# A change to a kernel

A Trainium2 kernel in raw Bass. Each change is traced through the code before it is run; then its result is given, and at the end why.

## The inputs

From the reference program:

~~~python
D_MODEL = 1024
BATCH = 1
SEQ = 2048
DEPTH = 1
DEC_BATCH = 1
DEC_SEQ = 256
PAST_LEN = 128
CONV_WIDTH = 512
CONV_GROUPS = 8
CONV_K = 3
DN_HEADS = 4
DN_DK = 128
DN_DV = 128
DN_QK = DN_HEADS * DN_DK
DN_V = DN_HEADS * DN_DV
DN_CONV_K = 3
DN_CHUNK = 64
MIX_WIDTH = CONV_WIDTH + DN_V
PROJ_WIDTH = 3 * CONV_WIDTH + 2 * DN_QK + DN_V + DN_V + 4 * DN_HEADS
N_GROUPS = 4
EXPERTS_PER_GROUP = 8
N_EXPERTS = N_GROUPS * EXPERTS_PER_GROUP
TOP_K = 2
EXPERT_FF = 512
MOE_BLOCK = 128
EPS = 1e-6
kernel_name = 'hymba_conv_gdn_hmoe_encoder'
_drawn_inputs = setup_inputs
def setup_inputs(seed: int = 0) -> dict:
    key = jax.random.key(seed)
    ks = jax.random.split(key, 24)
    f32 = jnp.float32
    nrm = lambda k, shape, scale: jax.random.normal(k, shape, f32) * scale
    gain = lambda k, shape: 1.0 + 0.02 * jax.random.normal(k, shape, f32)
    dt = jnp.exp(jax.random.uniform(ks[8], (DEPTH, 2, DN_HEADS), f32,
                                    math.log(1e-3), math.log(0.1)))
    return {
        'x_prompt': jax.random.normal(ks[0], (BATCH, SEQ, D_MODEL), f32),
        'x_sample': jax.random.normal(ks[1], (DEC_BATCH, DEC_SEQ, D_MODEL), f32),
        'norm1_g': gain(ks[2], (DEPTH, D_MODEL)),
        'w_in': nrm(ks[3], (DEPTH, D_MODEL, PROJ_WIDTH), D_MODEL ** -0.5),
        'conv_a_w': nrm(ks[4], (DEPTH, CONV_K, CONV_WIDTH), CONV_K ** -0.5),
        'conv_a_norm_g': gain(ks[5], (DEPTH, CONV_WIDTH)),
        'dn_conv_w': nrm(ks[6], (DEPTH, DN_CONV_K, 2 * DN_QK + DN_V), DN_CONV_K ** -0.5),
        'dn_a_log': jnp.log(jax.random.uniform(ks[7], (DEPTH, 2, DN_HEADS), f32, 1.0, 16.0)),
        'dn_dt_bias': dt + jnp.log(-jnp.expm1(-dt)),
        'dn_norm_g': gain(ks[9], (DEPTH, DN_DV)),
        'w_o': nrm(ks[10], (DEPTH, MIX_WIDTH, D_MODEL), MIX_WIDTH ** -0.5),
        'norm2_g': gain(ks[11], (DEPTH, D_MODEL)),
        'router_group_w': nrm(ks[12], (DEPTH, D_MODEL, N_GROUPS), D_MODEL ** -0.5),
        'router_group_b': nrm(ks[13], (DEPTH, N_GROUPS), 0.01),
        'router_expert_w': nrm(ks[14], (DEPTH, D_MODEL, N_EXPERTS), D_MODEL ** -0.5),
        'router_expert_b': nrm(ks[15], (DEPTH, N_EXPERTS), 0.01),
        'w1': nrm(ks[16], (DEPTH, N_EXPERTS, D_MODEL, EXPERT_FF), D_MODEL ** -0.5),
        'w3': nrm(ks[17], (DEPTH, N_EXPERTS, D_MODEL, EXPERT_FF), D_MODEL ** -0.5),
        'w2': nrm(ks[18], (DEPTH, N_EXPERTS, EXPERT_FF, D_MODEL), EXPERT_FF ** -0.5),
        'final_norm_g': gain(ks[19], (D_MODEL,)),
    }
def setup_inputs(seed=0):
    import zlib
    import numpy as np
    out = dict(_drawn_inputs(seed))
    spreads = {}
    factors = {'dn_norm_g': 3.724,
     'router_group_b': 15.959,
     'router_expert_b': 18.223,
     'final_norm_g': 8.059,
     'conv_a_norm_g': 4.562,
     'norm2_g': 3.559}
    for name, (base, spread) in spreads.items():
        noise = np.random.default_rng([zlib.crc32(name.encode()), seed]).standard_normal(out[name].shape)
        drawn = base * np.exp(spread * noise) if base else spread * noise
        out[name] = __import__('jax').numpy.asarray(drawn.astype(out[name].dtype))
    for name, factor in factors.items():
        out[name] = (out[name] * factor).astype(out[name].dtype)
    return out
~~~

## The kernel

This version passes the check below. Parts that the changes do not touch are left out, as marked.

~~~python
from contextlib import ExitStack
import numpy as np
import concourse.bass as bass
from concourse import mybir
F32 = mybir.dt.float32
F32R = mybir.dt.float32r
I32 = mybir.dt.int32
ALU = mybir.AluOpType
ACT = mybir.ActivationFunctionType
AX = mybir.AxisListType
P = 128
LONG, SHORT = 2048, 256
# ... lines 13 to 17 left out
HEADS = 4
# ... lines 19 to 29 left out
NG, EPG, NE, FF = 4, 8, 32, 512
MAXB = (2 * T + NE * (P - 1)) // P
MAXB += MAXB % 2
LEVELS = 7
BASE = 3
def bcast(ap, n, axis):
    v = ap.unsqueeze(axis)
    shape = list(v.shape)
    shape[axis] = n
    return v.broadcast_to(shape)
# ... lines 40 to 42 left out
    def sb(self, name, shape, dt=F32):
        return self.ctx.enter_context(self.nc.sbuf_tensor(self.phase + name, shape, dt))
# ... lines 45 to 52 left out
def constants(nc, k, dram):
    with ExitStack() as ctx:
        b = Bufs(nc, ctx, "constants_")
        cleared, loaded = b.sem("ident_cleared"), b.sem("gain_loaded")
# ... lines 57 to 137 left out
def normalise(nc, k, dram, hT):
    with ExitStack() as ctx:
        b = Bufs(nc, ctx, "normalise_")
        U = 3
# ... lines 142 to 146 left out
        loaded = [b.sem(f"x_loaded{p}") for p in range(U)]
# ... lines 148 to 189 left out
        def _(dve):
            def scale(p, t):
# ... lines 192 to 213 left out
        def _(pe):
            def turn(p, j, t, banks_used=True):
                pe.wait_ge(scaled, t + 1)
                for h in range(2):
                    if banks_used:
                        pe.wait_ge(copied[1], t * 2 + (h + 1 - 2 * U))
                    for c in range(4):
                        m = pe.transpose(tp[p][h][:, c, :], xn[p][:, (4 * h + c) * P:(4 * h + c + 1) * P], k["ident"][:, :])
                    m.then_inc(turned, 1)
# ... lines 223 to 228 left out
def project(nc, k, dram, hT, feat, ab_rows, lg):
    with ExitStack() as ctx:
# ... lines 231 to 279 left out
        def _(sp):
# ... lines 281 to 286 left out
            def store(j, c, g):
                lo, hi, a, z = CHUNKS[c]
                row = g + {"q": 0, "k": HEADS, "v": 2 * HEADS, "z": 3 * HEADS, "b": 4 * HEADS}[j]
# ... lines 290 to 340 left out
        def _(pool):
            def split(j, g, n):
                s = SLOT[j]
                at, uses = USE[j]
                pool.wait_ge(w_loaded[s], g * (16 * uses) + 16 * (at + 1))
                pool.sem_inc(begun, 1)
                pool.tensor_copy(high[s][:, :, :], whole[s][:, :, :]).then_inc(w_high, 1)
                pool.wait_ge(w_high, n)
                pool.tensor_tensor(low[s][:, :, :], whole[s][:, :, :], high[s][:, :, :].bitcast(F32), ALU.subtract).then_inc(w_split[s], 1)
# ... lines 350 to 435 left out
        def _(act):
            def to_raw(j, c, g):
# ... lines 438 to 445 left out
                act.activation(raw[i % 2][:, at:at + proj], bank[u % 6][:, 0:proj], ACT.Copy).then_inc(free[u % 6], 1)
# ... lines 447 to 474 left out
            def roots(j, c, g):
                cols, n = geometry(c)[3], norm_no(j, c)
                scale, bias = {"b": (1.0 / 64, k["eps"]), "q": (float(P), k["eps128"]), "k": (1.0, k["eps"])}[j]
                act.wait_ge(nready[n % 2], g * (NORMS // 2) + (n // 2 + 1))
                act.wait_ge(normed, g * NORMS + (n + 1))
                act.activation(nrm[:, 0:cols], nbank[n % 2][:, 0:cols], ACT.Sqrt, bias=bias[:, :], scale=scale).then_inc(nfree[n % 2], 1)
# ... lines 481 to 504 left out
            for c in range(NCH):
                act.wait_ge(side_stored[c % 2], 16 * (G * NC // 2 + c // 2 + 1))
                act.wait_ge(ready[c], G * (UNITS // 6) + 1)
                act.activation(side[c % 2][0:16, 0:CH], bank[c][0:16, 0:CH], ACT.Copy).then_inc(ab_set, 1)
        @block.vector
        def _(dve):
# ... lines 511 to 515 left out
            def gate_h(c, g):
# ... lines 517 to 525 left out
                dve.tensor_tensor(raw[i % 2][:, at:at + proj], bank[u % 6][:, 0:proj], side[c % 2][:, 0:proj], ALU.mult).then_inc(free[u % 6], 1)
            def conv(j, c, g):
                i, cols = item(j, c), geometry(c)[3]
                src, dst = raw[i % 2], out[i % 4][:, 0:cols]
                table, row = (k["cw_mix"], g) if j == "b" else (k["cw_qkv"], g + "qkv".index(j) * HEADS)
# ... lines 531 to 533 left out
                dve.tensor_scalar(dst, src[:, 0:cols], w[0], None, ALU.mult).then_inc(chain, 1)
                dve.wait_ge(chain, g * (2 * ITEMS) + (2 * i + 1))
                dve.scalar_tensor_tensor(out=dst, in0=src[:, 1:cols + 1], scalar=w[1], in1=dst, op0=ALU.mult, op1=ALU.add).then_inc(chain, 1)
                dve.wait_ge(chain, g * (2 * ITEMS) + (2 * i + 2))
                dve.scalar_tensor_tensor(out=dst, in0=src[:, 2:cols + 2], scalar=w[2], in1=dst, op0=ALU.mult, op1=ALU.add).then_inc(convolved, 1)
            def gate_b(c, g):
# ... lines 540 to 544 left out
                dve.tensor_tensor(o, bank[u % 6][:, first:first + cols], o, ALU.mult).then_inc(free[u % 6], 1)
            def norm(j, c, g):
# ... lines 547 to 551 left out
                if j == "b":
                    m = dve.scalar_tensor_tensor(out=o, in0=o, scalar=k["cg_mix"][:, bass.ds(g, 1)], in1=r, op0=ALU.mult, op1=ALU.mult)
                else:
                    m = dve.tensor_tensor(o, o, r, ALU.mult)
# ... lines 556 to 570 left out
def decays(nc, k, ab_rows, gates, gc_rows, O):
    with ExitStack() as ctx:
        b = Bufs(nc, ctx, "decays_")
        abT = b.sb("abT", [16, T])
        loaded, rows_stored = b.sem("ab_loaded"), b.sem("gc_rows_stored")
# ... lines 576 to 588 left out
        def _(sp):
            sp.dma_start(abT[:, :], ab_rows).then_inc(loaded, 16)
# ... lines 591 to 598 left out
        def _(pe):
            pe.wait_ge(loaded, 16)
# ... lines 601 to 604 left out
            for d in range(2):
                pe.matmul(pg[d][:, 0], k["tri"][:, d, :], gg[:, d], start=True, stop=True, skip_group_check=True)
                pe.matmul(pg[d][:, 1], k["ones"][:, :].bitcast(F32), gg[:, d], start=False, stop=True, skip_group_check=True).then_inc(sums, 1)
# ... lines 608 to 611 left out
        def _(dve):
# ... lines 613 to 619 left out
            link(dve.tensor_tensor(x[:, :, 0:8], ab[:, :, 0:8], bcast(k["dtb"][:, :], NT, 1), ALU.add))
            link(dve.tensor_scalar(x[:, :, 8:16], ab[:, :, 8:16], -1.0, None, ALU.mult))
            link(dve.scalar_tensor_tensor(out=nx[:, :, :], in0=x[:, :, :], scalar=-1.0, in1=x[:, :, :], op0=ALU.mult, op1=ALU.min))
            dve.wait_ge(ac, 3)
            link(dve.scalar_tensor_tensor(out=x[:, :, :], in0=x[:, :, :], scalar=0.0, in1=lg[:, :, :], op0=ALU.max, op1=ALU.add))
            for d in range(2):
                dve.scalar_tensor_tensor(out=gg[:, d], in0=x[:, :, 4 * d:4 * d + 4], scalar=-1.0,
                                         in1=bcast(rate[:, 4 * d:4 * d + 4], NT, 1), op0=ALU.mult, op1=ALU.mult).then_inc(g_done, 1)
# ... lines 628 to 630 left out
            for d in range(2):
                soft = x[:, :, 8 + 4 * d:12 + 4 * d]
                dve.wait_ge(gc_set, d + 1)
                link(dve.scalar_tensor_tensor(out=gates[:, d, :, 0:4], in0=soft, scalar=-1.0, in1=gc[:, d], op0=ALU.mult, op1=ALU.subtract))
                dve.tensor_tensor(tail[:, d], pg[d][:, 1], gates[:, d, :, 0:4], ALU.add).then_inc(tail_set, 1)
        @block.scalar
        def _(act):
            act.activation(rate[:, :], k["alog"][:, :], ACT.Exp).then_inc(ac, 1)
            act.wait_ge(dv, 3)
            act.activation(ex[:, :, :], nx[:, :, :], ACT.Exp).then_inc(ac, 1)
            act.wait_ge(ac, 2)
            act.activation(lg[:, :, :], ex[:, :, :], ACT.Ln, bias=k["one"][:, :]).then_inc(ac, 1)
            for d in range(2):
                act.wait_ge(gc_turned, d + 1)
                act.activation(rows[:, d, :], pr[d][0:NT * HEADS, :], ACT.Copy).then_inc(rows_set, 1)
            for d in range(2):
                act.wait_ge(tail_set, d + 1)
                act.activation(gates[:, d, :, 4:8], tail[:, d], ACT.Exp)
                act.activation(gates[:, d, :, 8:12], pg[d][:, 1], ACT.Exp)
def delta(nc, k, gates, gc_rows, feat, O):
    with ExitStack() as ctx:
# ... lines 652 to 660 stand in the diff
            v["M"] = b.sb(f"M{d}", [P, LEVELS - BASE - 1, HEADS, P])
            v["blk"] = b.sb(f"blk{d}", [P, HEADS, 8])
            v["A"] = [b.ps(f"prep{d}{n}", [P, HEADS, P]) for n in range(2)]
            v["B"] = [b.ps(f"scan{d}{n}", [P, HEADS, P]) for n in range(2)]
            L.append(v)
        spread = b.sb("spread", [P, 2, HEADS, 8, 8])
        X8, block64 = b.sb("X8", [P, 2 * HEADS, 8]), b.sb("block64", [P, 8, 8])
        sems = ("loaded0 loaded1 row_loaded0 row_loaded1 masked gates_set kk qk kturned vturned eg_set dec_set lt_set near_set blk_set spread_set qkT_set keT_set "
                "qdT_set M_set kdec_set vtok_set R_set T_set far_set R_copied X_ready X_set dR_ready kS_ready rv_set Tv_ready vn_set "
                "o_ready o_added kv_ready S_set").split()
        E = [{n: b.sem(f"{n}{d}") for n in sems} for d in range(2)]
        local_ready, base, begun8 = b.sem("local_ready"), b.sem("base_steps"), b.sem("X8_begun")
        block = ctx.enter_context(nc.Block())
        lanes = [(d, L[d], E[d]) for d in range(2)]
        NL = LEVELS - BASE
        NM = NL - 1
        HALF = ((slice(0, 64), slice(64, P)), (slice(64, P), slice(0, 64)))
        CORNERS = HALF[0]
        local = L[0]["A"][0]
        step8, solved8 = (L[1]["A"][0][:, n, 0:16 * HEADS].rearrange("p (m r) -> p m r", r=8) for n in range(2))
# ... lines 681 to 688 left out
        def more(a):
            return not isinstance(a, int) or a + 1 < NT
        def second(a):
            return not isinstance(a, int) or a >= 2
        def state(c):
            return c + 2 if isinstance(c, int) and c >= LT_TILES else c + 1
        @block.sync
        def _(sp):
            def step(a, c, r):
                if a is None:
                    return
                for d, v, e in lanes:
                    if second(a):
                        sp.wait_ge(e["masked"], a - 1)
                        sp.wait_ge(e["eg_set"], a - 1)
                    sp.dma_start(v["row"][r][:, :, :].rearrange("p h c -> p (h c)"),
                                 gc_rows[d, bass.ds(tile(d, a), 1), :].rearrange("a n -> (a n)").partition_broadcast(P)).then_inc(e[f"row_loaded{r}"], 16)
                for d, v, e in lanes:
                    if second(a):
                        sp.wait_ge(e["qdT_set"], a - 1)
                        sp.wait_ge(e["qk"], a - 1)
                    sp.dma_start(v["in"][r][:, :, :], feat[0:3 * HEADS, :, bass.ds(tile(d, a) * P, P)]
                                 .rearrange("c p t -> p c t")).then_inc(e[f"loaded{r}"], 16)
            run(sp, step)
        @block.gpsimd
        def _(pool):
            def mask_row(a, r):
                for d, v, e in lanes:
                    pool.wait_ge(e[f"row_loaded{r}"], (a - r) * 8 + 16)
# ... lines 718 to 746 stand in the diff
            def take_gates(a):
                for d, v, e in lanes:
                    if a >= 3:
                        act.wait_ge(e["kdec_set"], a - 2)
                        act.wait_ge(e["S_set"], state(a - 3) + 1)
                    act.activation(v["gs"][a % 3][:, :], gates[:, d, bass.ds(tile(d, a), 1), :].rearrange("p a c -> p (a c)"), ACT.Copy).then_inc(e["gates_set"], 1)
            def grow(a, r):
                for d, v, e in lanes:
# ... lines 755 to 769 stand in the diff
                    wait_if_any(act, e["o_ready"], c)
                    act.activation(v["vn"][:, :, :], v["B"][1][:, :, :], ACT.Copy).then_inc(e["vn_set"], 1)
            def step(a, c, r):
                if a is None:
                    new_values(c)
                    return
                for d, v, e in lanes:
                    act.wait_ge(e["kturned"], a + 1)
                    if second(a):
                        act.wait_ge(e["kv_ready"], c)
# ... lines 780 to 793 stand in the diff
                    for d, v, e in lanes:
# ... lines 795 to 813 stand in the diff
            def by_heads(out, lhsT, rhs, start=True, stop=True):
# ... lines 815 to 845 stand in the diff
                pe.wait_ge(E[0]["lt_set"], a + 1)
                pe.matmul(local[:, :, :], k["block8"][:, :], spread[:, :, :, :, :], start=True, stop=True).then_inc(local_ready, 1)
            def inverse(a, l, n):
                for d, v, e in lanes:
                    if n == 0:
                        pe.wait_ge(e["T_set"], a * NL + (l + 1))
# ... lines 852 to 871 stand in the diff
                for d, v, e in which:
                    of = lambda name: lambda h: v[name][r][:, h, :]
                    S, rv, vn = (lambda h, x=x: v[x][:, h, :] for x in ("S", "rv", "vn"))
                    if n == 0:
                        pe.wait_ge(e["S_set"], state(c))
                        wait_if_any(pe, e["o_added"], c)
                        pe.wait_ge(e["keT_set"], c + 1)
                        by_heads(v["B"][0], of("keT"), S).then_inc(e["kS_ready"], 1)
                    elif n == 1:
                        if a is not None:
                            pe.wait_ge(e["vtok_set"], a + 1)
                        pe.wait_ge(e["rv_set"], c + 1)
                        pe.wait_ge(e["R_copied"], c + 1)
                        by_heads(v["B"][1], of("R"), rv).then_inc(e["Tv_ready"], 1)
                    elif n == 2:
                        pe.wait_ge(e["qdT_set"], c + 1)
                        by_heads(v["B"][0], of("qdT"), S, stop=False)
                    elif n == 3:
                        pe.wait_ge(e["vn_set"], c + 1)
                        by_heads(v["B"][1], of("kdec"), vn).then_inc(e["kv_ready"], 1)
                    else:
                        by_heads(v["B"][0], of("qkT"), vn, start=False).then_inc(e["o_ready"], 1)
            def step(a, c, r):
                s = (lambda n, which=lanes: scan(c, 1 - r, n, which, a)) if c is not None else (lambda n, which=lanes: None)
                if a is None:
# ... lines 897 to 916 stand in the diff
            def residual(c, r):
                for d, v, e in lanes:
                    dve.wait_ge(e["vtok_set"], c + 1)
                    dve.wait_ge(e["kS_ready"], c + 1)
                    dve.tensor_tensor(v["rv"][:, :, :], v["vtok"][r][:, :, :], v["B"][0][:, :, :], ALU.subtract).then_inc(e["rv_set"], 1)
            def advance(d, c):
                v, e = L[d], E[d]
                dve.wait_ge(e["kv_ready"], c + 1)
                dve.wait_ge(e["S_set"], state(c))
                for h in range(HEADS):
                    m = dve.scalar_tensor_tensor(out=v["S"][:, h, :], in0=v["S"][:, h, :], scalar=v["gs"][c % 3][:, 8 + h:9 + h],
                                                 in1=v["B"][1][:, h], op0=ALU.mult, op1=ALU.add)
                m.then_inc(e["S_set"], 1)
            def emit(d, c):
                v, e = L[d], E[d]
                dve.wait_ge(e["o_ready"], c + 1)
                wait_if_any(dve, E[1 - d]["o_added"], c)
                out = O[:, bass.ds(tile(d, c), 1), :].rearrange("p a (h c) -> p (a h) c", h=HEADS)
                dve.tensor_tensor(out, v["B"][0][:, :, :], out, ALU.add).then_inc(e["o_added"], 1)
            def clear_state(c):
                for d, v, e in lanes:
                    if c:
                        dve.wait_ge(e["S_set"], c + 1)
# ... lines 940 to 945 stand in the diff
                dve.wait_ge(local_ready, a + 1)
                for j in range(7):
                    w = 7 - j
                    if j:
                        dve.wait_ge(base, a * 15 + 2 * j)
                    dve.tensor_tensor(step8[:, :, 0:w], whole[:, :, j, j + 1:8], bcast(X8[:, :, j], w, 2), ALU.mult).then_inc(base, 1)
                    dve.wait_ge(base, a * 15 + (2 * j + 1))
                    if j == 0:
                        dve.tensor_tensor(X8[:, :, 1:8], unit[:, :, 1:8], step8[:, :, 0:w], ALU.subtract).then_inc(base, 1)
                    else:
                        dve.tensor_tensor(X8[:, :, j + 1:8], X8[:, :, j + 1:8], step8[:, :, 0:w], ALU.subtract).then_inc(base, 1)
                dve.wait_ge(base, a * 15 + 14)
                dve.tensor_copy(solved8[:, :, :], X8[:, :, :]).then_inc(base, 1)
                dve.wait_ge(base, a * 15 + 15)
            def turn(d, v, e, a, l):
                dve.wait_ge(e["R_set"], a * NL + (l + 1))
                if l == NM:
                    near, far = ((0, 32), (96, 64))[d]
                    dve.transpose(v["Tc"][far:far + 32, :, near % 64:near % 64 + 32], v["Rc"][near:near + 32, :, far % 64:far % 64 + 32]).then_inc(e["T_set"], 1)
                    return
                flat = [x.rearrange("p h c -> p (h c)") for x in (v["Tc"][:, :, :], v["Rc"][:, :, :])]
                dve.transpose(*flat).then_inc(e["T_set"], 1)
            def step(a, c, r):
                if a is None:
                    residual(c, 1 - r)
                    for d in range(2):
                        advance(d, c)
                        emit(d, c)
# ... lines 974 to 1022 stand in the diff
    for u in range(3):
        step(u % 2, u)
    with eng.Fori(1, (NT - 2) // 2) as j:
        step(1, j * 2 + 1)
        step(0, j * 2 + 2)
    for u in (NT - 1, NT):
        step(u % 2, u)
def parts_of(u):
    if not isinstance(u, int):
        return True, True, True
    return u < NT, u + 1 < NT, u >= 1
def wait_if_any(eng, sem, value):
    if not isinstance(value, int) or value > 0:
        eng.wait_ge(sem, value)
def output(nc, k, dram, feat, O, lg, x2_rows, xn_rows):
    with ExitStack() as ctx:
        b = Bufs(nc, ctx, "output_")
        (wo,), (wl,) = over(nc, b, ("wo",), [P, KD, D])
# ... lines 1041 to 1052 left out
        names = ("o_squared o_rooted o_inverted on_set on_turned mix_set y_ready x2_set x_squared x_rooted x_inverted "
                 "xn_set x_turned xT_set lg_ready lg_set w_high w_split m_high m_split splits_begun").split()
        e = {n: b.sem("out_" + n) for n in names}
        const = b.sem("out_const")
        loaded = [b.sem(f"out_loaded{p}") for p in range(2)]
# ... lines 1058 to 1066 left out
        def _(sp):
            def load(p, t):
                cols = bass.ds(t * P, P)
                sp.dma_start(mixT[p][:, 0:4, :], feat[16:20, :, cols].rearrange("c p t -> p c t")).then_inc(loaded[p], 16)
                sp.dma_start(z[p][:, :, :], feat[12:16, :, cols].rearrange("c p t -> p c t")).then_inc(loaded[p], 16)
                sp.dma_start(x[p][:, :], dram["x"][cols, :]).then_inc(loaded[p], 16)
# ... lines 1073 to 1104 left out
        def _(act):
            def begin(p, t):
# ... lines 1107 to 1111 left out
                act.activation(rt[p][:, :], ss[p][:, :], ACT.Sqrt, bias=k["eps"][:, :], scale=1.0 / P).then_inc(e["o_rooted"], 1)
            def step(p, u):
                project_, begin_, end_ = parts_of(u)
                t = u - 1
                if end_:
# ... lines 1117 to 1119 left out
                    act.activation(rt2[1 - p][:, :], ss2[1 - p][:, :], ACT.Sqrt, bias=k["eps"][:, :], scale=1.0 / D).then_inc(e["x_rooted"], 1)
                if begin_:
                    begin(1 - p, u + 1)
                if end_:
                    act.wait_ge(e["x_turned"], t + 1)
                    for n in range(2):
                        m = act.activation(xT[1 - p][:, 4 * n:4 * n + 4, :], tX[n][:, :, :], ACT.Copy)
                    m.then_inc(e["xT_set"], 1)
            begin(0, 0)
            for i in range(KD):
                act.wait_ge(wo_in[i], 16)
                act.activation(wh[:, i, :], wo[:, i, :], ACT.Copy).then_inc(e["w_high"], 1)
# ... lines 1132 to 1175 left out
        def _(dve):
            def begin(p, t):
# ... lines 1178 to 1181 left out
                dve.tensor_tensor(on[p][:, :, :], src, bcast(ri[p][:, :], P, 2), ALU.mult).then_inc(e["on_set"], 1)
            def gate(p, t):
                dve.wait_ge(e["on_turned"], t + 1)
                through_slot(dve, loaded[p], t, p, 48)
                dve.scalar_tensor_tensor(out=mixT[p][:, 4:8, :], in0=tA[:, :, :], scalar=dg[:, :], in1=z[p][:, :, :],
                                         op0=ALU.mult, op1=ALU.mult).then_inc(e["mix_set"], 1)
            def step(p, u):
                project_, begin_, end_ = parts_of(u)
                t = u - 1
                if end_:
# ... lines 1192 to 1197 left out
                    dve.scalar_tensor_tensor(out=xn[1 - p][:, :], in0=x2[1 - p][:, :], scalar=ri2[1 - p][:, :], in1=g2[:, :],
                                             op0=ALU.mult, op1=ALU.mult).then_inc(e["xn_set"], 1)
# ... lines 1200 to 1209 left out
                if end_:
                    dve.wait_ge(e["lg_ready"], t + 1)
                    dst = lg[:, bass.ds(t, 1), :].rearrange("p a c -> p (a c)")
                    dve.tensor_tensor(dst, lgp[:, 0:NG + NE], rb[:, :], ALU.add).then_inc(e["lg_set"], 1)
# ... lines 1214 to 1216 left out
            for i in range(KD):
                dve.wait_ge(e["w_high"], i + 1)
                dve.tensor_tensor(wl[:, i, :], wo[:, i, :], wh[:, i, :].bitcast(F32), ALU.subtract).then_inc(e["w_split"], 1)
            software_pipeline(dve, step)
        @block.gpsimd
        def _(pool):
            def split(p, t):
                for half in range(2):
                    ks = slice(4 * half, 4 * half + 4)
                    if half:
                        pool.wait_ge(e["mix_set"], t + 1)
                    else:
                        through_slot(pool, loaded[p], t, p, 48)
                        if not isinstance(t, int) or t >= 2:
                            pool.wait_ge(e["y_ready"], t - 1)
                    pool.sem_inc(e["splits_begun"], 1)
                    pool.tensor_copy(mh[p][:, ks, :], mixT[p][:, ks, :]).then_inc(e["m_high"], 1)
                    pool.wait_ge(e["m_high"], t * 2 + (half + 1))
                    pool.tensor_tensor(ml[p][:, ks, :], mixT[p][:, ks, :], mh[p][:, ks, :].bitcast(F32), ALU.subtract).then_inc(e["m_split"], 1)
# ... lines 1236 to 1240 left out
def route(nc, k, lg, slot_gate, table, idx, dram, m):
    with ExitStack() as ctx:
# ... lines 1243 to 1255 left out
        A = [b.sb(f"A{c}", [P, NT, NG, EPG]) for c in range(2)]
# ... lines 1257 to 1268 left out
        row, blk = ([b.sb(f"slot_{n}{c}", [P, NT]) for c in range(2)] for n in ("row", "block"))
# ... lines 1270 to 1280 left out
        gates_set = b.sem("route_gates_set")
# ... lines 1282 to 1313 left out
        def _(pe):
            pe.wait_ge(ones_set, 2)
            pe.wait_ge(both_set, 2)
            for h, first, last in ((0, 0, H), (1, H, NT + 1)):
                m = pe.matmul(rank[h][:, :, :], lower[:, :], both[:, first:last, :], start=True, stop=False, skip_group_check=True)
                for by in range(1, last):
                    a = max(first, by)
                    m = pe.matmul(rank[h][:, a - first:last - first, :], ones[:, :], both[:, a - by:last - by, :], start=False, stop=by == last - 1,
                                  skip_group_check=True)
# ... lines 1323 to 1417 left out
KQ = KD // 2
# ... lines 1419 to 1444 left out
def experts(nc, k, dram, m, table, idx, slot_gate, xn_rows, x2_rows):
    with ExitStack() as ctx:
        b = Bufs(nc, ctx, "experts_")
        W = {n: (m[n], low, w) for n, low, w in zip(("w1", "w3"), m["lows"], m["whole"])}
# ... lines 1449 to 1495 left out
        def _(dve):
            def split_w13(p, x, j):
                for i, (n, q) in enumerate(PARTS):
                    high, low, loaded = (t[:, p, q * KQ:(q + 1) * KQ, :] for t in W[n])
# ... lines 1500 to 1574 left out
        def _(pe):
            def turn(p, blk):
                pe.wait_ge(gathered, blk * 16 + 16)
                wait_if_any(pe, e["high_set"], blk)
                wait_if_any(pe, e["raw_set"], blk)
                for c in range(KD):
                    m = pe.transpose(tX[c // 4][:, c % 4, :], xg[:, c * P:(c + 1) * P], k["ident"][:, :])
                m.then_inc(e["turned"], 1)
# ... lines 1583 to 1672 left out
def finish(nc, k, dram, x2_rows, y):
    with ExitStack() as ctx:
        b = Bufs(nc, ctx, "finish_")
        U = 9
# ... lines 1677 to 1741 left out
                "lvl": m.sb("lvl", [P, 2, LEVELS - BASE, P]),
# ... lines 1743 to 1805 left out
~~~

## The check

Each version is built for the chip and then run in the instruction-level simulator with its race detector on. The run must end, and the outputs must be finite and agree with the reference within bounds. A version can fail by a data race, a semaphore race, a deadlock, NaN or inf, wrong values, a read of memory that it has not written, or a refusal by the build. The simulator fills memory that was never written with NaN and refuses most reads of bytes that still belong to an earlier tile.

## Change 1, to the kernel above

~~~diff
--- before.py
+++ after.py
@@ -652,9 +652,9 @@
         b = Bufs(nc, ctx, "delta_")
         L = []
         for d in range(2):
-            v = {n: b.sb(f"{n}{d}", [P, HEADS, P]) for n in "masked eg dec lt near rv vn S".split()}
+            v = {n: b.sb(f"{n}{d}", [P, HEADS, P]) for n in "masked eg near rv vn S".split()}
             v.update({n: b.sb(f"{n}{d}", [P, HEADS, 64]) for n in ("Rc", "Tc", "Xc")})
-            for n in "keT qdT kdec vtok qkT R row".split():
+            for n in "keT qdT kdec vtok qkT R row dec lt".split():
                 v[n] = [b.sb(f"{n}{d}_{r}", [P, HEADS, P]) for r in range(2)]
             v["gs"] = [b.sb(f"gs{d}_{r}", [P, 12]) for r in range(3)]
             v["in"] = [b.sb(f"qkv{d}_{r}", [P, 3 * HEADS, P]) for r in range(2)]
@@ -718,29 +718,36 @@
                     wait_if_any(pool, e["dec_set"], a)
                     pool.tensor_tensor(v["masked"][:, :, :], v["row"][r][:, :, :], bcast(k["neg"][:, d, :], HEADS, 1),
                                        ALU.add).then_inc(e["masked"], 1)
+            def nearest(a, r):
+                for d, v, e in lanes:
+                    pool.wait_ge(e["lt_set"], a + 1)
+                    wait_if_any(pool, e["blk_set"], a)
+                    pool.tensor_tensor(v["near"][:, :, :], v["lt"][r][:, :, :], bcast(k["strict8"][:, d, :], HEADS, 1), ALU.mult).then_inc(e["near_set"], 1)
+            def grown(d, a, c, r):
+                v, e = L[d], E[d]
+                pool.wait_ge(e[f"loaded{r}"], (a - r) * 8 + 16)
+                pool.wait_ge(e["eg_set"], a + 1)
+                if second(a):
+                    pool.wait_ge(e["o_ready"], c)
+                pool.tensor_tensor(v["keT"][r][:, :, :], v["in"][r][:, HEADS:2 * HEADS, :], v["eg"][:, :, :], ALU.mult).then_inc(e["keT_set"], 1)
+                pool.tensor_tensor(v["qdT"][r][:, :, :], v["in"][r][:, 0:HEADS, :], v["eg"][:, :, :], ALU.mult).then_inc(e["qdT_set"], 1)
             def step(a, c, r):
                 if a is None:
                     return
-                for d, v, e in lanes:
-                    pool.wait_ge(e["lt_set"], a + 1)
-                    wait_if_any(pool, e["blk_set"], a)
-                    pool.tensor_tensor(v["near"][:, :, :], v["lt"][:, :, :], bcast(k["strict8"][:, d, :], HEADS, 1), ALU.mult).then_inc(e["near_set"], 1)
                 for l in range(NM):
                     for d, v, e in lanes:
                         if l == 0:
                             wait_if_any(pool, e["X_ready"], a * NL)
-                        pool.tensor_tensor(v["M"][:, l], v["lt"][:, :, :], bcast(k["lvl"][:, d, l, :], HEADS, 1),
+                        pool.tensor_tensor(v["M"][:, l], v["lt"][r][:, :, :], bcast(k["lvl"][:, d, l, :], HEADS, 1),
                                            ALU.mult).then_inc(e["M_set"], 1)
                     if l == 0 and more(a):
                         mask_row(a + 1, 1 - r)
-                for d, v, e in lanes:
-                    pool.wait_ge(e[f"loaded{r}"], (a - r) * 8 + 16)
-                    pool.wait_ge(e["eg_set"], a + 1)
-                    if second(a):
-                        pool.wait_ge(e["o_ready"], c)
-                    pool.tensor_tensor(v["keT"][r][:, :, :], v["in"][r][:, HEADS:2 * HEADS, :], v["eg"][:, :, :], ALU.mult).then_inc(e["keT_set"], 1)
-                    pool.tensor_tensor(v["qdT"][r][:, :, :], v["in"][r][:, 0:HEADS, :], v["eg"][:, :, :], ALU.mult).then_inc(e["qdT_set"], 1)
+                grown(0, a, c, r)
+                if more(a):
+                    nearest(a + 1, 1 - r)
+                grown(1, a, c, r)
             mask_row(0, 0)
+            nearest(0, 0)
             run(pool, step)
         @block.scalar
         def _(act):
@@ -755,15 +762,22 @@
                     act.wait_ge(e[f"row_loaded{r}"], (a - r) * 8 + 16)
                     wait_if_any(act, e["qdT_set"], a)
                     act.activation(v["eg"][:, :, :], v["row"][r][:, :, :], ACT.Exp).then_inc(e["eg_set"], 1)
-            def decay(a):
-                for d, v, e in lanes:
-                    act.wait_ge(e["gates_set"], a + 1)
-                    act.wait_ge(e["masked"], a + 1)
-                    wait_if_any(act, e["lt_set"], a)
-                    wait_if_any(act, e["qkT_set"], a)
-                    for h in range(HEADS):
-                        m = act.activation(v["dec"][:, h, :], v["masked"][:, h, :], ACT.Exp, bias=v["gs"][a % 3][:, h:h + 1])
-                    m.then_inc(e["dec_set"], 1)
+            def decay(d, a, r):
+                v, e = L[d], E[d]
+                act.wait_ge(e["gates_set"], a + 1)
+                act.wait_ge(e["masked"], a + 1)
+                if second(a):
+                    act.wait_ge(e["lt_set"], a - 1)
+                    act.wait_ge(e["qkT_set"], a - 1)
+                for h in range(HEADS):
+                    m = act.activation(v["dec"][r][:, h, :], v["masked"][:, h, :], ACT.Exp, bias=v["gs"][a % 3][:, h:h + 1])
+                m.then_inc(e["dec_set"], 1)
+            def values(a, c, r):
+                for d, v, e in lanes:
+                    act.wait_ge(e["vturned"], a + 1)
+                    if second(a):
+                        act.wait_ge(e["rv_set"], c)
+                    act.activation(v["vtok"][r][:, :, :], v["B"][1][:, :, :], ACT.Copy).then_inc(e["vtok_set"], 1)
             def new_values(c):
                 for d, v, e in lanes:
                     act.wait_ge(e["Tv_ready"], c + 1)
@@ -780,14 +794,10 @@
                     for h in range(HEADS):
                         m = act.activation(v["kdec"][r][:, h, :], v["A"][1][:, h], ACT.Copy, scale=v["gs"][a % 3][:, 4 + h:5 + h])
                     m.then_inc(e["kdec_set"], 1)
-                for d, v, e in lanes:
-                    act.wait_ge(e["vturned"], a + 1)
-                    if second(a):
-                        act.wait_ge(e["rv_set"], c)
-                    act.activation(v["vtok"][r][:, :, :], v["B"][1][:, :, :], ACT.Copy).then_inc(e["vtok_set"], 1)
+                grow(a, r)
                 if more(a):
                     take_gates(a + 1)
-                    decay(a + 1)
+                    decay(0, a + 1, 1 - r)
                 if c is not None:
                     new_values(c)
                 for l in range(NL):
@@ -795,19 +805,22 @@
                         act.wait_ge(e["X_ready"], a * NL + (l + 1))
                         late = HALF[d][1] if l == NM else slice(0, P)
                         act.activation(v["Xc"][late, :, :], v["A"][1][late, :, 0:64], ACT.Copy).then_inc(e["X_set"], 1)
+                    if l == 0 and more(a):
+                        decay(1, a + 1, 1 - r)
+                if more(a):
+                    values(a + 1, a, 1 - r)
                 for d, v, e in lanes:
                     early, late = HALF[d]
                     act.wait_ge(e["dR_ready"], a * NL + NL)
-                    act.activation(v["R"][r][early, :, late], v["A"][0][early, :, 0:64], ACT.Copy, scale=-1.0).then_inc(e["far_set"], 1)
+                    act.activation(v["R"][r][early, :, late], v["A"][1][early, :, 64:P], ACT.Copy, scale=-1.0).then_inc(e["far_set"], 1)
                 for d, v, e in lanes:
                     for q in CORNERS:
                         m = act.activation(v["R"][r][q, :, q], v["Rc"][q, :, :], ACT.Copy)
                     m.then_inc(e["R_copied"], 1)
-                if more(a):
-                    grow(a + 1, 1 - r)
             take_gates(0)
-            grow(0, 0)
-            decay(0)
+            for d in range(2):
+                decay(d, 0, 0)
+            values(0, None, 0)
             run(act, step)
         @block.tensor
         def _(pe):
@@ -815,31 +828,39 @@
                 for h in range(HEADS):
                     m = pe.matmul(out[:, h], lhsT(h), rhs(h), start=start and h == 0, stop=stop, skip_group_check=True)
                 return m
-            def by_corners(out, lhsT, rhs):
+            def by_corners(out, o, lhsT, rhs):
                 for h in range(HEADS):
                     for q in CORNERS:
-                        m = pe.matmul(out[q, h, 0:64], lhsT(q, h), rhs(q, h), start=h == 0, stop=True, skip_group_check=True)
+                        m = pe.matmul(out[q, h, o], lhsT(q, h), rhs(q, h), start=h == 0, stop=True, skip_group_check=True)
                 return m
             def turn(out, src):
                 for h in range(HEADS):
                     m = pe.transpose(out[:, h], src(h), k["ident"][:, :])
                 return m
-            def products(a, c, r, n):
-                for d, v, e in lanes:
-                    q, kk, vv = (lambda h, o=o: v["in"][r][:, o * HEADS + h, :] for o in range(3))
-                    if n == 0:
-                        pe.wait_ge(e[f"loaded{r}"], (a - r) * 8 + 16)
-                        wait_if_any(pe, e["far_set"], a)
-                        by_heads(v["A"][0], kk, kk).then_inc(e["kk"], 1)
-                    elif n == 1:
-                        turn(v["A"][1], kk).then_inc(e["kturned"], 1)
-                    elif n == 2:
-                        if c is not None:
-                            pe.wait_ge(e["S_set"], state(c))
-                        turn(v["B"][1], vv).then_inc(e["vturned"], 1)
-                    else:
-                        pe.wait_ge(e["kdec_set"], a + 1)
-                        by_heads(v["A"][1], kk, q).then_inc(e["qk"], 1)
+            def of(v, o, r):
+                return lambda h: v["in"][r][:, o * HEADS + h, :]
+            def gram(d, a, r):
+                v, e = L[d], E[d]
+                pe.wait_ge(e[f"loaded{r}"], (a - r) * 8 + 16)
+                if a:
+                    pe.wait_ge(e["R_set"], (a - 1) * NL + 1)
+                by_heads(v["A"][0], of(v, 1, r), of(v, 1, r)).then_inc(e["kk"], 1)
+            def turn_keys(a, r):
+                for d, v, e in lanes:
+                    pe.wait_ge(e[f"loaded{r}"], (a - r) * 8 + 16)
+                    wait_if_any(pe, e["far_set"], a)
+                    turn(v["A"][1], of(v, 1, r)).then_inc(e["kturned"], 1)
+            def turn_values(a, r):
+                for d, v, e in lanes:
+                    pe.wait_ge(e[f"loaded{r}"], (a - r) * 8 + 16)
+                    wait_if_any(pe, e["vtok_set"], a)
+                    if second(a):
+                        pe.wait_ge(e["S_set"], state(a - 2) + 1)
+                    turn(v["B"][1], of(v, 2, r)).then_inc(e["vturned"], 1)
+            def queries(a, r):
+                for d, v, e in lanes:
+                    pe.wait_ge(e["kdec_set"], a + 1)
+                    by_heads(v["A"][1], of(v, 1, r), of(v, 0, r)).then_inc(e["qk"], 1)
             def local_matrices(a):
                 for d, v, e in lanes:
                     pe.wait_ge(e["spread_set"], a + 1)
@@ -852,20 +873,20 @@
                         pe.wait_ge(e["M_set"], a * NM + (l + 1))
                         if l == 0:
                             pe.wait_ge(e["qkT_set"], a + 1)
-                        by_corners(v["A"][1], lambda q, h: v["M"][q, l, h, q], lambda q, h: v["Tc"][q, h, :]).then_inc(e["X_ready"], 1)
+                        by_corners(v["A"][1], slice(0, 64), lambda q, h: v["M"][q, l, h, q], lambda q, h: v["Tc"][q, h, :]).then_inc(e["X_ready"], 1)
                     else:
                         pe.wait_ge(e["X_set"], a * NL + (l + 1))
-                        by_corners(v["A"][0], lambda q, h: v["Xc"][q, h, :], lambda q, h: v["Rc"][q, h, :]).then_inc(e["dR_ready"], 1)
-            def join(a, n):
+                        by_corners(v["A"][1], slice(64, P), lambda q, h: v["Xc"][q, h, :], lambda q, h: v["Rc"][q, h, :]).then_inc(e["dR_ready"], 1)
+            def join(a, r, n):
                 for d, v, e in lanes:
                     pe.wait_ge(e["X_set" if n else "T_set"], a * NL + NL)
                 for h in range(HEADS):
                     for d, v, e in lanes:
                         early, late = HALF[d]
                         if n == 0:
-                            m = pe.matmul(v["A"][1][late, h, 0:64], v["lt"][early, h, late], v["Tc"][early, h, :], start=h == 0, stop=True, skip_group_check=True)
+                            m = pe.matmul(v["A"][1][late, h, 0:64], v["lt"][r][early, h, late], v["Tc"][early, h, :], start=h == 0, stop=True, skip_group_check=True)
                         else:
-                            m = pe.matmul(v["A"][0][early, h, 0:64], v["Xc"][late, h, :], v["Rc"][late, h, :], start=h == 0, stop=True, skip_group_check=True)
+                            m = pe.matmul(v["A"][1][early, h, 64:P], v["Xc"][late, h, :], v["Rc"][late, h, :], start=h == 0, stop=True, skip_group_check=True)
                         if h == HEADS - 1:
                             m.then_inc(e["dR_ready" if n else "X_ready"], 1)
             def scan(c, r, n, which, a=None):
@@ -897,20 +918,30 @@
                     for n in range(5):
                         s(n)
                     return
-                for n in range(4):
-                    products(a, c, r, n)
+                turn_keys(a, r)
                 s(0)
-                local_matrices(a)
+                queries(a, r)
                 s(1)
                 s(2)
-                s(3)
                 for l in range(NM):
-                    inverse(a, l, 0)
-                    inverse(a, l, 1)
-                    if l < 2:
-                        s(4, lanes[l:l + 1])
-                join(a, 0)
-                join(a, 1)
+                    for n in range(2):
+                        inverse(a, l, n)
+                        if l == 0 and more(a):
+                            gram(n, a + 1, 1 - r)
+                        if l == 1:
+                            s(3, lanes[n:n + 1])
+                        if l == 2:
+                            s(4, lanes[n:n + 1])
+                join(a, r, 0)
+                if more(a):
+                    turn_values(a + 1, 1 - r)
+                join(a, r, 1)
+                if more(a):
+                    local_matrices(a + 1)
+            for d in range(2):
+                gram(d, 0, 0)
+            turn_values(0, 0)
+            local_matrices(0)
             run(pe, step)
         @block.vector
         def _(dve):
@@ -940,6 +971,23 @@
                     dve.memset(v["S"][:, :, :], 0.0).then_inc(e["S_set"], 1)
             def local_view(d):
                 return slice(None, None, -1) if d else slice(None)
+            def decayed(d, a, r):
+                v, e = L[d], E[d]
+                dve.wait_ge(e["dec_set"], a + 1)
+                dve.wait_ge(e["kk"], a + 1)
+                if second(a):
+                    dve.wait_ge(e["M_set"], (a - 1) * NM)
+                    dve.wait_ge(e["X_ready"], (a - 1) * NL)
+                dve.tensor_tensor(v["lt"][r][:, :, :], v["A"][0][:, :, :], v["dec"][r][:, :, :], ALU.mult).then_inc(e["lt_set"], 1)
+            def block_sums(d, a):
+                v, e = L[d], E[d]
+                dve.wait_ge(e["near_set"], a + 1)
+                dve.tensor_reduce(v["blk"][:, :, local_view(d)], v["near"][:, :, :].rearrange("p h (b r) -> p h r b", r=8),
+                                  AX.X, ALU.add).then_inc(e["blk_set"], 1)
+                dve.wait_ge(e["blk_set"], a + 1)
+                wait_if_any(dve, local_ready, a)
+                one = k["unit8"][:, d * HEADS:(d + 1) * HEADS, :]
+                dve.tensor_tensor(spread[:, d], bcast(v["blk"][:, :, :], 8, 2), bcast(one, 8, 3), ALU.mult).then_inc(e["spread_set"], 1)
             def solve(a):
                 whole = local[:, :, :].rearrange("p h c -> p (h c)").rearrange("p (m j r) -> p m j r", j=8, r=8)
                 unit = k["unit8"][:, :, :]
@@ -974,49 +1022,45 @@
                     return
                 if isinstance(c, int) and c == LT_TILES:
                     clear_state(c)
-                for d, v, e in lanes:
-                    dve.wait_ge(e["dec_set"], a + 1)
-                    dve.wait_ge(e["kk"], a + 1)
-                    wait_if_any(dve, e["M_set"], a * NM)
-                    dve.tensor_tensor(v["lt"][:, :, :], v["A"][0][:, :, :], v["dec"][:, :, :], ALU.mult).then_inc(e["lt_set"], 1)
-                for d, v, e in lanes:
-                    dve.wait_ge(e["near_set"], a + 1)
-                    dve.tensor_reduce(v["blk"][:, :, local_view(d)], v["near"][:, :, :].rearrange("p h (b r) -> p h r b", r=8),
-                                      AX.X, ALU.add).then_inc(e["blk_set"], 1)
-                    dve.wait_ge(e["blk_set"], a + 1)
-                    wait_if_any(dve, local_ready, a)
-                    one = k["unit8"][:, d * HEADS:(d + 1) * HEADS, :]
-                    dve.tensor_tensor(spread[:, d], bcast(v["blk"][:, :, :], 8, 2), bcast(one, 8, 3), ALU.mult).then_inc(e["spread_set"], 1)
-                for d, v, e in lanes:
-                    dve.wait_ge(e["qk"], a + 1)
-                    dve.tensor_tensor(v["qkT"][r][:, :, :], v["A"][1][:, :, :], v["dec"][:, :, :], ALU.mult).then_inc(e["qkT_set"], 1)
+                solve(a)
                 if c is not None:
                     residual(c, 1 - r)
-                solve(a)
                 for d, v, e in lanes:
                     wait_if_any(dve, e["R_copied"], a)
                     part = bcast(solved8[:, d * HEADS:(d + 1) * HEADS, local_view(d)], 8, 2)
                     dve.tensor_tensor(v["Rc"][:, :, :].rearrange("p h (b r) -> p h b r", r=8), part, bcast(block64[:, :, :], HEADS, 1),
                                       ALU.mult).then_inc(e["R_set"], 1)
                     turn(d, v, e, a, 0)
-                if c is not None:
-                    advance(0, c)
+                for d, v, e in lanes:
+                    dve.wait_ge(e["qk"], a + 1)
+                    dve.tensor_tensor(v["qkT"][r][:, :, :], v["A"][1][:, :, :], v["dec"][r][:, :, :], ALU.mult).then_inc(e["qkT_set"], 1)
                 for l in range(NM):
                     for d, v, e in lanes:
                         dve.wait_ge(e["dR_ready"], a * NL + (l + 1))
-                        dve.tensor_tensor(v["Rc"][:, :, :], v["Rc"][:, :, :], v["A"][0][:, :, 0:64], ALU.subtract).then_inc(e["R_set"], 1)
+                        dve.tensor_tensor(v["Rc"][:, :, :], v["Rc"][:, :, :], v["A"][1][:, :, 64:P], ALU.subtract).then_inc(e["R_set"], 1)
                         turn(d, v, e, a, l + 1)
-                    if c is not None:
-                        if l == 0:
-                            advance(1, c)
-                        else:
-                            emit(l - 1, c)
+                    if l == 0:
+                        if more(a):
+                            for d in range(2):
+                                decayed(d, a + 1, 1 - r)
+                    else:
+                        if c is not None:
+                            advance(l - 1, c)
+                        if more(a):
+                            block_sums(l - 1, a + 1)
+                if c is not None:
+                    for d in range(2):
+                        emit(d, c)
             for d, v, e in lanes:
                 early, late = HALF[d]
                 for R in v["R"]:
                     dve.memset(R[late, :, early], 0.0)
             dve.tensor_tensor(block64[:, :, :].rearrange("p b r -> p (b r)"), k["block8"][:, 0:64], k["block8"][:, 64:P], ALU.add)
             clear_state(0)
+            for d in range(2):
+                decayed(d, 0, 0)
+            for d in range(2):
+                block_sums(d, 0)
             dve.tensor_copy(X8[:, :, 0:1], k["unit8"][:, :, 0:1])
             run(dve, step)
 def software_pipeline(eng, step):
~~~

### Trace

1. The diff in order.
   - Buffers: `dec` and `lt` now have two slots each.
   - Pool: `nearest(a+1)` moves between `grown(0)` and `grown(1)`, and `M` reads `lt[r]`.
   - ACT: `grow(a)` moves into step a, `decay` runs per lane, and `values(a+1)` follows the X copies. The far block is read from `A[1]` columns 64:128.
   - PE: `gram(a+1)`, `turn_values(a+1)` and `local_matrices(a+1)` run one step early. X goes to `A[1]` columns 0:64 and dR to 64:128. `s(3)` and `s(4)` move to levels 1 and 2.
   - DVE: `decayed` and `block_sums` run one step early, `solve` comes first, and `advance` and `emit` come later.

2. Space. Two names, two lanes and one extra slot of 4·128·4 = 2048 bytes give 8 KiB. The delta buffers come to about 141 KiB, and `O` at 18 tiles adds 36 KiB. The persistent remainder is partly left out, so no exact total can be formed. Nothing printed exceeds the roughly 208 KiB usable.

3. Constants: LEVELS 7 and BASE 3 give NL = 4 and NM = 3. NT = 2304/128 = 18. Advances happen at l = 1 for lane 0 and l = 2 for lane 1, so both lanes advance every step. `block_sums` likewise covers both lanes.

4. Does the prologue start?
   - Pool `mask_row(0,0)` needs only the row load. ACT `take_gates(0)` and `decay(d,0,0)` then give `dec_set` 1.
   - PE `gram` gives `kk` 1, DVE `decayed` gives `lt_set` 1, and pool `nearest(0,0)` gives `near_set` 1.
   - `block_sums` gives `spread_set` 1, and PE `local_matrices(0)` gives `local_ready` 1.
   - `turn_values(0,0)` precedes that and feeds `values(0,None,0)`.
   - `grow(0)` comes in step 0 after `kturned` 1, and nothing earlier waits for it. The chain is open-ended.

5. `A[0]` is now written early. Does `gram(d,a+1)` overwrite `local`, `step8` or `solved8` while in use?
   - It waits `R_set` ≥ a·4+1. That increment is lane d's first `Rc` product of step a, issued after `solve(a)`, so `local` has been read.
   - Lane 1's bank holds `solved8`, which both lanes read. DVE reads it for lane 0, then `turn` waits lane 0's `R_set` before lane 1's product. Lane 1's `R_set` therefore covers both reads.
   - `local_matrices(a+1)` waits `E[0]["lt_set"]` ≥ a+2, after lane 0's gram has been consumed. `step8` is next written after `decayed(1,a+1)` on DVE. The bank is ordered.

6. `A[1]` is shared by X and dR. `start` at h == 0 clears bits over the bank in the written quadrants, as the Trainium skill's PSUM page states, and clears no data.
   - X of level l is copied before dR, because dR waits `X_set` a·4+l+1. Later heads find clear bits and overwrite, which is wanted.
   - X of level l+1 waits `T_set` a·4+l+2, after DVE read dR for `R_set`.
   - Join: dR into `[early, h, 64:P]` waits `X_set` a·4+4 of both lanes. ACT's far read waits `dR_ready` a·4+4, and the next `turn_keys` waits `far_set` ≥ a+1.
   - `queries` waits `kdec_set`, and the first X waits `qkT_set`. No two engines meet on the bank.

7. `B[1]` is filled early. In step 5 (c = 4), `turn_values(6)` waits `S_set` ≥ state(4)+1 = 6, the value after `advance(4)`, which read `B[1]`.
   - `values(6,5,·)` waits `vturned` 7 and `rv_set` ≥ 5. Residual 4 is the fifth, and it read the slot of tile 4.
   - In step 6, `s(1)` waits `vtok_set` ≥ 7 before overwriting `B[1]`.
   - At step 16, `turn_values(17)` waits 17, which `advance(15)` gives. Step 17 clears to 18, and state(16) = 18 agrees.

8. Slots of `lt`. `decayed(a+1)` waits `M_set` ≥ a·3 and `X_ready` ≥ a·4, so all M products and the join of tile a−1 are done. `nearest(a−1)` preceded those M products. For `dec`, `decay(d,a+1)` waits `lt_set` ≥ a and `qkT_set` ≥ a, which are both readers of tile a−1. Both pairs are right.

9. `masked` and `near` stay single. `mask_row(a+1)` waits `dec_set` ≥ a+1. `nearest(a+1)` waits `blk_set` ≥ a+1. Both name the previous reader. `eg` is rewritten after `qdT_set` ≥ a. The row DMA for a+2 waits `masked` and `eg_set` ≥ a+1, which still covers the later `grow`.

10. Do the new orders form a cycle in step a?
    - ACT `decay(0,a+1)` precedes `new_values`. It needs pool `mask_row(a+1)` after the level-0 M products, which need `X_ready` a·4; `mask_row(a+1)` itself needs `dec_set` ≥ a+1 and the row load, on `masked` and `eg_set` ≥ a. All come from step a−1 or the pool itself.
    - DVE waits `dec_set` a+2 of lane 1 after level 0. ACT gives it after the two level-0 X copies, which PE made earlier.
    - DVE at l = 1 waits `near_set` a+2. Pool needs `grown(0,a)`, whose `eg_set` a+1 comes early on ACT and whose `o_ready` is only ≥ a−1, plus `lt_set` a+2 already given at l = 0.
    - `advance(0)` needs `s(3)` of lane 0, placed after `inverse(1,0)`, which PE reaches without it.

11. End of the step. `turn_values(a+1)` follows X of the join and needs `advance(1,c)` at l = 2, which follows T of level 3 on DVE. ACT copies the join's X before waiting in `values`. PE reaches join 1 after `turn_values`, and `vtok_set` a+1 is old. `local_matrices(a+1)` then needs lane 1's `block_sums`, whose near product pool makes before `grown(1)`. No cycle appears.

12. Scan buffers.
    - `s(2)` overwrites kS after `rv_set` c+1 of both lanes was waited in `s(1)`.
    - `advance` writes `S` after `kv_ready`, which is later on PE than both reads of `S`.
    - `residual(c)` rewrites `rv` after `advance(c−1)` saw `kv_ready`.
    - `qkT[r]` is rewritten after `emit` of the previous step saw `o_ready`.
    - Opposite tiles of `O` are guarded by the other lane's `o_added` ≥ c.

13. Input slots. The load of tile a+1 waits `qdT_set` and `qk` ≥ a. Tile a−1's gram and value turn are earlier on PE than that `qk`. `gram`, `turn_keys` and `turn_values` each wait `loaded` with (a−r)·8+16.

14. `if a:` in `gram` may see a loop expression. `take_gates` already branches on `a >= 3`, but that does not show how plain truth behaves. If true, the wait is correct, and the lines of `run` are left out. This is a residual doubt.

15. Weighing. No fault follows from the printed lines. The riskiest access is `gram(1,a+1)` over the `solved8` bank, closed by `R_set` ≥ a·4+1. Next is `turn_values` over `B[1]`, closed by `S_set` ≥ state(a−2)+1 in its own index. The forecast is a pass, with small doubts about the space remainder and the expression test.

Verdict before the run: it passes the check (chance of passing: 84 in 100).

### Result

The version failed with a data race.

~~~text
RaceCondition: Single-core race (core 0)
READ(delta_X8) without proper synchronization with prior op WRITE(delta_X8) which is DVE instruction #602, but this READ is only synchronized with DVE instructions through #601.
Prior Instruction I-11421 : DVE TensorCopy out=[dt.float32@delta_X8_set:[[64, 128], [8, 8]]] in=[dt.float32@unit8_set:[[64, 128], [8, 8]]] 
Current Instruction I-11423 : DVE TensorTensor wait:S[delta_local_ready]>=1 out=[dt.float32@delta_prep10_set:[[512, 128], [8, 8], [1, 7]]] in=[dt.float32@delta_prep00_set+1:[[512, 128], [64, 8], [1, 7]], dt.float32@delta_X8_set:[[64, 128], [8, 8], [0, 7]]] op=AluOpType.mult  update:S[delta_base_steps]++1
~~~

## Trying a fix

The READ is the first product of `solve(0)`, I-11423: it reads `X8` column 0 and writes `step8` in `delta_prep10`. The WRITE is the prologue's `dve.tensor_copy(X8[:, :, 0:1], k["unit8"][:, :, 0:1])`, DVE instruction #602. That copy increments nothing. The READ waits only `local_ready` ≥ 1, which rests on `spread_set` of both lanes; coverage through #601 matches lane 1's `block_sums`, issued directly before the copy. Earlier, `block_sums` stood inside `step`, after the copy, so its increments covered it. The change put `block_sums(d, 0)` ahead of the copy and `solve(a)` first in `step`. It is enough that the copy precede a compute increment that the READ already follows. Placing it before `decayed(0, 0, 0)` supplies that without a new semaphore. The printed `block64` and `R` setups already stand earlier.

~~~diff
--- before.py
+++ after.py
@@ -1058,9 +1058,9 @@
             dve.tensor_tensor(block64[:, :, :].rearrange("p b r -> p (b r)"), k["block8"][:, 0:64], k["block8"][:, 64:P], ALU.add)
             clear_state(0)
+            dve.tensor_copy(X8[:, :, 0:1], k["unit8"][:, :, 0:1])
             for d in range(2):
                 decayed(d, 0, 0)
             for d in range(2):
                 block_sums(d, 0)
-            dve.tensor_copy(X8[:, :, 0:1], k["unit8"][:, :, 0:1])
             run(dve, step)
 def software_pipeline(eng, step):
~~~

The copy now precedes both lanes' `lt_set`, `blk_set` and `spread_set` increments, and `local_ready` ≥ 1 follows them, so the first read of `X8` is ordered after it. No buffer, count or wait changes, and the copy waits for nothing, so no cycle or space risk is added. The race appeared in the first `solve`, so a later fault in the moved steps could still be hidden; the printed waits show none. Chance of passing: 87 in 100.

The patched version passed the check.

The run confirms that issuing the copy before the prologue's `decayed` and `block_sums` ends the race, and that no second fault hid behind it in this check; the patched version was not run on a chip. The patch cures the fault with its single hunk. It adds no wait and gives up neither an overlap nor any part of the change.

## Why change 1 failed

The deciding rule: a wait vouches only for instructions issued up to the one whose increment it descends from, so an unsignalled write issued after that one stays uncovered, even on the reader's own queue. The Trainium skill's VectorE page agrees that its DRAIN does not make a same-engine read after write safe. Before the change, the spread products between copy and `solve` protected the read. Harm on a chip is not run: the read also waits for a PE round trip behind the last spread product, which may let the copy land, though nothing guarantees it.

The trace in hindsight. No step visited the unchanged line `dve.tensor_copy(X8[:, :, 0:1], k["unit8"][:, :, 0:1])`. Step 4 followed the prologue only to see that it starts, and took the chain towards `solve` no further than `local_ready` 1. Step 5 took `local`, `step8` and `solved8` out of `solve` but left out its SBUF operand `X8`. Neither asked which earlier DVE writes a satisfied `local_ready` covers.

The context lines at the end of the diff showed the order: `block_sums(d, 0)` is added above the copy, and `run(dve, step)` follows it. Listing what the block removed from `step` had stood between would have exposed the gap.

Step 15's "No fault follows from the printed lines" is therefore false. The orders of steps 5 to 13 stand unchanged in the patched version, which passed. Step 14's doubt did not materialise, since `if a:` stands in the patched version as well.

To carry over. When work is hoisted from a loop step into the prologue, take each unsignalled setup write beside it and check that the first reader's wait descends from the increment of a compute instruction issued after that write on its engine, or that an explicit drain stands between, even on the same VectorE queue.
